# A multi-block transformer forward pass with stick-breaking attention and gated pooling

A Trainium2 kernel in Tile, and a series of changes to it. Each change is traced through the code, then its result is given.

Weight chunks are loaded by `nc.sync` into `ws` tiles, split by ScalarE and VectorE into high and low float32r parts, and multiplied on TensorE in three terms that accumulate in PSUM. In the first block, pairs of output blocks are formed by seven products of a Strassen-like scheme, which `expand` interleaves with the products of neighbouring groups, while weight sums are built in the staging tiles. Generators started with `self.start` run attention heads, gates, pooling and spills beside the products, resumed by an accounted clock and limited to four side PSUM banks. Activations live in `u` slots of one SBUF pool. Gates and head outputs go to DRAM tiles and are loaded again for the later projections, with tracked dependencies and slot releases ordering the engines.

## The inputs

The reference program's inputs, by name, type and shape:

~~~text
x: float32 [1, 512, 2048]
meta_tokens: float32 [16, 2048]
norm_gain: float32 [1, 2048]
w_in: float32 [1, 2048, 10240]
pool_w: float32 [1, 4, 256, 256]
pool_scale: float32 [1, 1024]
w_attn_up: float32 [1, 1024, 2048]
w_pool_up: float32 [1, 1024, 2048]
w_out: float32 [1, 2048, 2048]
final_gain: float32 [2048]
attn_norm_g_2: float32 [2, 2048]
w_in_2: float32 [2, 2048, 4032]
swa_sinks_2: float32 [2, 16]
q_a_norm_g_2: float32 [2, 384]
kv_a_norm_g_2: float32 [2, 256]
w_q_b_2: float32 [2, 384, 1536]
w_kv_b_2: float32 [2, 256, 2048]
w_out_2: float32 [2, 2048, 2048]
final_norm_g_2: float32 [2048]
~~~

## The kernel

This version passes the check below. Parts that the changes do not touch are left out, as marked.

~~~python
import numpy as np
import concourse.bass as bass
import concourse.tile as tile
from concourse import mybir
F32 = mybir.dt.float32
F32R = mybir.dt.float32r
AF = mybir.ActivationFunctionType
ALU = mybir.AluOpType
AX = mybir.AxisListType
PSUM = bass.MemoryType.PSUM
DRAM = bass.MemoryType.DRAM
P = 128
D = 2048
KT = D // P
S = 512
META = 16
NT = S + META
EPS = 1e-6
CH = 1024
STAGE_BUFS = 6
H_BUFS = 3
L_BUFS = 3
AHEAD = 2
U_BUFS = 77
HALF = META + S // 2
UW = 2 * HALF
EVEN_ODD = [*range(0, KT, 2), *range(1, KT, 2)]
SIDE_BANKS = 4
STEP = 3500
C_ID, C_MASK, C_TRI, C_END = 0, 128, 256, 384
L_COS, L_SIN, L_D, L_END = 0, 512, 1024, 1536
V_NG, V_FG, V_G0, V_G1, V_FG2, V_PS, V_QA, V_KV, V_SK, V_END = 0, 16, 32, 48, 64, 80, 88, 94, 98, 130
ZC0 = [0, 112, 240, 368, 496]
ZW = [512, 400, 272, 144, 16]
ZN = [128, 128, 128, 128, 16]
def mmcost(n):
    return max(108.0, 216.0 * n / 512)
class Unit:
    def __init__(self, chunks, body):
        self.chunks = chunks
        self.body = body
class Job:
    def __init__(self, load=None, src=None, frees=(), half=False):
        self.load, self.src, self.frees, self.half = load, src or self, frees, half
        self.after = self.later = ()
        self.tile = None
        self.w = load.shape[-1] if load is not None else src.w
class Flush:
    pass
class Group:
    def __init__(self, blocks, X, evacs, cols, meta=0):
        self.b, self.X, self.evacs, self.cols, self.meta = blocks, X, evacs, cols, meta
class K:
    def __init__(self, nc, tc, ins, out):
        self.nc, self.tc, self.i, self.out = nc, tc, ins, out
        self.clock = 0.0
        self.gens = []
        self.side_live = 0
        self.hold = None
        self.held = []
    def U(self, name, dt=F32):
        return self.up.tile([P, UW], dt, tag="u", name=name)
    def UR(self, name):
        return self.U(name, F32R)
    def small(self, name):
        return self.smp.tile([P, 4], F32, tag="sm", name=name)
    def bank(self, name):
        return self.pp.tile([P, 512], F32, tag="b", name=name)
    def side_bank(self, name):
        self.side_live += 1
        return self.bank(name)
    def done(self, n=1):
        self.side_live -= n
    def start(self, gen, ready=0.0):
        g = [gen, self.clock + ready, 0, False]
        self.gens.append(g)
        return g
    def advance(self, g):
        try:
            cost, delay, need = next(g[0])
            self.clock += cost
            g[1] = self.clock + delay
# ... lines 83 to 92 left out
    def need(self, *gs):
        for g in gs:
            while not g[3]:
                if self.side_live + g[2] > SIDE_BANKS:
                    others = [x for x in self.gens if x is not g]
                    self.advance(others[0])
                else:
                    self.advance(g)
    def run(self, plan):
        plan = self.expand(plan)
        self.jobs = []
        for u in plan:
            if isinstance(u, Unit):
                for c in u.chunks:
                    if not isinstance(c, Job):
                        c = Job(load=c[0], half=True) if isinstance(c, tuple) else Job(load=c)
                        c.frees = (c,)
                    self.jobs.append(c)
        self.ci = self.si = self.di = self.raw = 0
        self.late = ()
        self.split_w = {}
        for u in plan:
            if isinstance(u, Unit):
                for cost in u.body():
                    self.clock += cost
# ... lines 118 to 121 left out
    def fetch(self, n):
        while self.di < min(n, len(self.jobs)):
            j = self.jobs[self.di]
            if j.load is not None:
                if self.raw >= STAGE_BUFS:
                    break
                self.raw += 1
                t = j.tile = self.wp.tile([P, CH], F32, tag="ws", bufs=STAGE_BUFS, name="ws")
                cuts = [0, 256, j.w] if self.di == 0 else [0, j.w]
                for a, b in zip(cuts, cuts[1:]):
                    self.nc.sync.dma_start(t[:, a:b], j.load[:, a:b])
            self.di += 1
    def ahead(self, n):
        n = min(n, len(self.jobs))
        while self.si < n:
            j = self.jobs[self.si]
            late = self.late
            self.late = j.later
            self.fetch(self.si + 1 + 3 * bool(j.after or late))
            t, w = j.src.tile, j.w
            h = self.wp.tile([P, CH], F32R, tag="wh", bufs=H_BUFS, name="wh")
            if j.half:
                h3 = h.rearrange("p (k c) -> p k c", c=P)
                t3 = t[:, :w].rearrange("p (k c) -> p k c", c=64)
                self.nc.scalar.copy(h3[:, :, :64], t3)
                self.nc.vector.tensor_tensor(h3[:, :, 64:], t3, h3[:, :, :64].bitcast(F32), ALU.subtract)
                l = None
            else:
                l = self.wp.tile([P, CH], F32R, tag="wl", bufs=L_BUFS, name="wl")
                cuts = [0, 256, w] if self.si == 0 else [0, w]
                for a, b in zip(cuts, cuts[1:]):
                    self.nc.scalar.copy(h[:, a:b], t[:, a:b])
                    self.nc.vector.tensor_tensor(l[:, a:b], t[:, a:b], h[:, a:b].bitcast(F32), ALU.subtract)
                    if self.si == 0 and a == 0:
                        self.first()
            self.split_w[self.si] = (h, l)
            self.raw -= len(j.frees)
            for x, y in j.after:
                self.nc.vector.tensor_tensor(x.tile[:, :w], x.tile[:, :w], y.tile[:, :w], ALU.add)
            for x, y in late:
                self.nc.gpsimd.dma_start(x.tile[:, :w], y, accum_op=ALU.add)
            self.si += 1
    def chunk(self):
        self.ahead(self.ci + 1 + AHEAD)
        self.fetch(self.si + STAGE_BUFS)
        w = self.split_w.pop(self.ci)
        self.ci += 1
        return w
    def expand(self, plan):
        out, left, mid = [], [], []
        for n, u in enumerate(plan):
            if isinstance(u, Group):
                p1, p2, q5, p3, p6, p7, q4 = self.products(u)
                x3, x7, x4 = [[x] for x in left] or ([], [], [])
                if isinstance(plan[n + 1], Flush):
                    out += [p1, *x3, *x7, *mid, q5, *x4, p6, p3, p7, p2, q4]
                else:
                    out += [p1, *x3, *x7, p2, q5, *x4, *mid, p6]
                left, mid = [p3, p7, q4], []
            elif isinstance(u, Flush):
                left = []
            elif left and isinstance(u, Unit):
                mid.append(u)
            else:
                out.append(u)
        return out
    def products(self, g):
        nc = self.nc
        b11, b21, b12, b22 = g.b
        st = {}
        lo, mid, hi = g.cols
        lom = lo - g.meta
        p1, p2, p6, p3 = Job(load=b11), Job(load=b21), Job(load=b22), Job(load=b12)
        q5, p7, q4 = Job(src=p1), Job(src=p3, frees=(p3,)), Job(src=p1, frees=(p1,))
        p2.frees = (p2,)
        p3.frees = (p6,)
        p6.src, p3.src = p1, p6
        p1.later = ((p1, b12),)
        q5.after = ((p1, p6),)
        p6.later = ((p3, b22), (p1, b21))
        job = {"p1": p1, "p2": p2, "p3": p3, "q5": q5, "p6": p6, "p7": p7, "q4": q4}
        def product(key, op, region, first, after):
            c0, c1 = (mid, hi) if op in ("A22", "S1", "S3") else (lom if key in ("p1", "p2", "p3", "p6") else lo, mid)
            def body():
                wh, wl = self.chunk()
                if first:
                    st[region] = self.bank("g" + region)
                o = st[region][:, c0 - lom:c1 - lom] if c0 < mid else st[region][:, lo - lom:mid - lom]
                mm = nc.tensor.matmul
                nj = len(g.X)
                for part in range(2):
                    for n in range(nj):
                        xh, xl, oh, ol = g.X[n][op]
                        xh, xl = xh[:, oh + c0:oh + c1], xl[:, ol + c0:ol + c1]
                        sl = slice(n * P, n * P + P)
                        if part == 0:
                            mm(o, wh[:, sl], xh, start=first and n == 0, stop=False, skip_group_check=True)
                            mm(o, wh[:, sl], xl, start=False, stop=False, skip_group_check=True)
                        else:
                            mm(o, wl[:, sl], xh, start=False, stop=n == nj - 1, skip_group_check=True)
                        if n % 4 == 3 or part == 0 and n % 2:
                            yield 4 * 118
                after(st[region])
            return Unit([job[key]], body)
        wide = slice(0, mid - lom)
        one, two = slice(lom, mid), slice(mid, hi)
        main = slice(lo - lom, mid - lom)
        def after1(a):
            st["y0"], st["y1"] = self.U("y0"), self.U("y1")
            nc.scalar.copy(st["y0"][:, two], a[:, main])
            if g.meta:
                nc.scalar.copy(st["y0"][:, hi:hi + g.meta], a[:, :g.meta])
        def after2(a):
            nc.scalar.copy(st["y0"][:, one], a[:, wide])
        def after5(c):
            nc.vector.tensor_tensor(st["y1"][:, two], c[:, main], st["y0"][:, two], ALU.subtract)
        def after6(b):
            y = st["y1"]
            nc.vector.tensor_tensor(y[:, lo:mid], b[:, main], st["y0"][:, two], ALU.add)
            if g.meta:
                nc.vector.tensor_tensor(y[:, lom:lo], b[:, :g.meta], st["y0"][:, hi:hi + g.meta], ALU.add)
        def after3(c):
            v = st["y1"][:, one]
            nc.vector.tensor_tensor(v, c[:, wide], v, ALU.subtract)
        def after7(b):
            w = st["y1"][:, two]
            nc.vector.tensor_tensor(w, w, b[:, main], ALU.subtract)
            g.evacs[1](st["y1"])
        def after4(b):
            nc.vector.tensor_tensor(st["y0"][:, two], b[:, main], st["y0"][:, two], ALU.add)
            g.evacs[0](st["y0"])
        return (product("p1", "A11", "a", True, after1), product("p2", "A12", "a", False, after2),
                product("q5", "S1", "c", True, after5), product("p3", "S4", "c", False, after3),
                product("p6", "S2", "b", True, after6), product("p7", "S3", "b", False, after7),
                product("q4", "A22", "b", False, after4))
    def mm3(self, out, a, b, start, stop, skip=False):
# ... lines 258 to 261 left out
        mm(out, al, bh, start=False, stop=stop, skip_group_check=skip)
    def low(self, l, src, h, eng=None):
        (eng or self.nc.vector).tensor_tensor(l, src, h.bitcast(F32), ALU.subtract)
    def split(self, h, l, src, eng=None):
        self.nc.scalar.copy(h, src)
        self.low(l, src, h, eng)
# ... lines 268 to 298 left out
    def release(self):
# ... lines 300 to 303 left out
        self.held.clear()
    def unit(self, src, rhs, evac, ntok=S, lo=0, kts=None, pre=None):
        nk = src.shape[-1] // P
        kts = kts or list(range(nk))
        chunks = [src[:, c:min(c + CH, nk * P)] for c in range(0, nk * P, CH)]
        def body():
            if pre:
                pre()
            if ntok <= 512:
                b = self.bank("pm")
                outs = [(b[:, :ntok], lo, lo + ntok)]
            else:
                h = ntok // 2
                b = [self.bank("pm"), self.bank("pm2")]
                outs = [(b[0][:, :h], lo, lo + h), (b[1][:, :h], lo + h, lo + ntok)]
            for c in range(len(chunks)):
                w = self.chunk()
                yield from self.gemm(w, kts[c * 8:c * 8 + 8], rhs, outs, c == 0, c == len(chunks) - 1)
            self.evacuate(evac, b)
# ... lines 323 to 325 left out
        def body():
            bs = [self.bank("pm") for _ in srcs]
            for c in range(2):
                for n, b in enumerate(bs):
                    w = self.chunk()
                    yield from self.gemm(w, kts[c * 8:c * 8 + 8], rhs, [(b[:, :S], lo, lo + S)], c == 0, c == 1)
                    if c == 1:
                        self.evacuate(evacs[n], b)
# ... lines 334 to 367 left out
    def halves(self, acc, n):
        h, l = self.UR("ach"), self.UR("acl")
        self.split(h[:, :n], l[:, :n], acc[:, :n])
        return [h, l]
# ... lines 372 to 384 left out
    def build(self):
        nc, tc, i = self.nc, self.tc, self.i
        with tc.tile_pool(name="cst", bufs=1) as cp, tc.tile_pool(name="wp", bufs=1, reuse_waits="tile") as self.wp, \
                tc.tile_pool(name="up", bufs=U_BUFS, reuse_waits="tile") as self.up, \
                tc.tile_pool(name="smp", bufs=16, reuse_waits="tile") as self.smp, \
                tc.tile_pool(name="pp", bufs=8, space=PSUM, reuse_waits="tile") as self.pp, \
                tc.tile_pool(name="dp", bufs=1, space=DRAM) as self.dp, tc.manual_schedule():
            nc.scalar.preload_act_table_set("natural_log_exp_and_others")
            self.vec = cp.tile([P, V_END], F32, name="vec")
            self.cst = cp.tile([P, C_TRI], F32, name="cst")
            self.ident = self.cst[:, C_ID:C_ID + P]
            self.maskneg = self.cst[:, C_MASK:C_MASK + P]
            self.ones = cp.tile([P, P], F32, name="ones")
            nc.vector.memset(self.ones, 1.0)
            self.trir = cp.tile([P, 2 * P], F32R, name="trir")
            self.rsb = cp.tile([P, NT], F32, name="rsb")
            self.v4 = [cp.tile([16, 2, P], F32R, name=f"v4_{n}") for n in range(2)]
            self.xs = [self.dp.tile([KT, P, S], F32, name=f"xs{n}") for n in range(2)]
            self.smd = self.dp.tile([2 * KT, P, S], F32, name="smd")
            self.oad = [self.dp.tile([8, P, S], F32, name=f"oad{n}") for n in range(2)]
            self.opd = [self.dp.tile([8, P, S], F32, name=f"opd{n}") for n in range(2)]
# ... lines 406 to 410 left out
    def vcol(self, base, n):
        return self.vec[:, base + n:base + n + 1]
    def block1(self, plan):
# ... lines 414 to 483 left out
        def build3():
            self.need(st["build"])
            for j, b in enumerate(b3):
                h, l = self.X[2 * j]
                c = slice(HALF, NT)
                self.split(h[:, c], l[:, c], b[:, c])
            self.X.clear()
        X = self.X
        XS = self.XS = []
        b3 = []
        hd = [dict() for _ in range(8)]
        self.oa, self.op = [None] * 8, [None] * 8
        def wt(n):
            return i["w_in"][n]
        def rs_mult(y, c=1.0, lo=META):
            nc.vector.scalar_tensor_tensor(y[:, lo:NT], y[:, lo:NT], c, self.rsb[:, lo:NT], ALU.mult, ALU.mult)
        def gate_gen(y, done):
            yield 0, 0, 0
            e, p = self.U("sg"), y[:, META:NT]
            nc.vector.tensor_scalar(e[:, :S], p, -80.0, None, ALU.max)
            yield 0, 1500, 0
# ... lines 505 to 509 left out
            yield 0, 1500, 0
            nc.gpsimd.tensor_tensor(e[:, :S], p, e[:, :S], ALU.mult)
            done(e)
        def ev_gate(d, key):
            def f(y):
                rs_mult(y)
                d["g", key] = self.start(gate_gen(y, lambda e: d.__setitem__(key, e)), 1500)
            return f
        def split_gen(y, lo, done, eng=None):
            yield 0, 0, 0
            h, l = self.UR("eh"), self.UR("el")
            nc.scalar.copy(h[:, :NT - lo], y[:, lo:NT])
            yield 0, 1000, 0
            self.low(l[:, :NT - lo], y[:, lo:NT], h[:, :NT - lo], eng)
            done((h, l))
        def ev_q(d):
            def f(y):
                rs_mult(y, P ** -0.5)
                d["gq"] = self.start(split_gen(y, META, lambda r: d.__setitem__("q", r)), 1500)
            return f
        def ev_k(d):
            def f(y):
                rs_mult(y, 1.0, 0)
                def done(r):
                    d["k"] = r
                    self.need(d["gq"])
                    d["gen"] = self.start(self.stick(d))
                self.start(split_gen(y, 0, done, nc.gpsimd), 1500)
            return f
        def ev_v(d):
            def f(y):
                rs_mult(y, 1.0, 0)
                d["v"] = y
            return f
        def group(n0, n1, evacs, meta=0):
            blocks = [i["w_in"][n][:, c:c + CH] for n in (n0, n1) for c in (0, CH)]
            return Group(blocks, XS, evacs, (META, HALF, NT), meta)
        def sig(n, p):
            self.start(sig_gen(n, p), 1500)
        def sig_gen(n, p):
            yield 0, 0, 0
            e = self.U("sg")
            nc.vector.tensor_scalar(e[:, :S], p, -80.0, None, ALU.max)
            yield 0, 1500, 0
            nc.scalar.activation(e[:, :S], e[:, :S], AF.Exp, scale=-1.0)
            yield 0, 500, 0
            nc.scalar.activation(e[:, :S], e[:, :S], AF.Ln, bias=1.0)
            yield 0, 500, 0
            nc.scalar.activation(e[:, :S], e[:, :S], AF.Exp, scale=-1.0)
            nc.scalar.dma_start(self.smd[n], e[:, :S])
        def ev_m(n):
            def f(b):
                p = self.U("p")
                nc.vector.tensor_tensor(p[:, :S], b, self.rsb[:, META:NT], ALU.mult)
                sig(n, p[:, :S])
            return f
        def sv_m(n):
            def f(y):
                rs_mult(y)
                sig(n, y[:, META:NT])
            return f
        us, gps, ug = {}, {}, {}
        def ev_u(t):
            def f(u):
                rs_mult(u, 1.0, 0)
                ug[t] = self.start(pool_gen(t, u), 1500)
            return f
        def pool_gen(t, u):
# ... lines 578 to 581 left out
            while k < w:
                nx = self.U("win")
                lo = META - w + 2 * k
                nc.gpsimd.tensor_tensor(nx[:, lo:NT], cur[:, lo:NT], cur[:, lo - k:NT - k], ALU.add)
                cur, k = nx, 2 * k
                yield 0, 1400, 0
            pl = self.U("pl")
            nc.vector.scalar_tensor_tensor(pl[:, :S], cur[:, META:NT], 1.0 / w, u[:, META:NT], ALU.mult, ALU.subtract)
            yield 0, 1000, 0
            h, l = self.UR("plh"), self.UR("pll")
            nc.scalar.copy(h[:, :S], pl[:, :S])
            yield 0, 1000, 0
            self.low(l[:, :S], pl[:, :S], h[:, :S])
            us[t] = (h, l)
        def spill_gen(t, src, dst):
            yield 0, 0, 0
            h, l = self.UR("sph"), self.UR("spl")
            nc.scalar.copy(h[:, :S], src[:, :S])
            nc.scalar.dma_start(dst[0][t], h[:, :S].bitcast(F32))
            yield 0, 1000, 0
            self.low(l[:, :S], src[:, :S], h[:, :S])
            yield 0, 1500, 0
            nc.scalar.dma_start(dst[1][t], l[:, :S].bitcast(F32))
        def mix(g):
            chunks = [i["w_pl"][g]]
            def body():
                w = self.chunk()
                self.need(ug.pop(2 * g), ug.pop(2 * g + 1), gps["g", 2 * g], gps["g", 2 * g + 1])
                rhs = [us.pop(2 * g), us.pop(2 * g + 1)]
                for e in range(2):
                    b = self.bank("pm")
                    yield from self.gemm(w, [0, 1], rhs, [(b, 0, S)], True, True, off=e * P, stride=2 * P)
                    t = 2 * g + e
                    o = self.U("opf")
                    nc.vector.scalar_tensor_tensor(o[:, :S], b, self.vcol(V_PS, t), gps.pop(t)[:, :S], ALU.mult, ALU.mult)
                    self.start(spill_gen(t, o, self.opd), 1500)
            return Unit(chunks, body)
        def reload(dst, src, ts):
            def f():
                for t in ts:
                    h, l = dst[t] = self.UR("rh"), self.UR("rl")
                    nc.sync.dma_start(h[:, :S].bitcast(F32), src[0][t])
                    nc.sync.dma_start(l[:, :S].bitcast(F32), src[1][t])
            return f
        self.spill_gen = spill_gen
        NP = 8
        plan.append(load)
        plan.append(self.pair_unit([wt(48), wt(49)], X, [ev_m(0), ev_m(1)], lo=META, kts=EVEN_ODD))
        for n in range(2, NP):
            plan.append(self.unit(wt(48 + n), X, ev_m(n), lo=META, kts=EVEN_ODD))
        plan.append(build3)
        def gate_group(n):
            return [group(48 + n, 49 + n, (sv_m(n), sv_m(n + 1)))]
        ms_ = iter(range(NP, 2 * KT, 2))
        rest = []
        for g in range(4):
            a, b = 2 * g, 2 * g + 1
            rest.append([group(40 + a, 41 + a, (ev_gate(gps, a), ev_gate(gps, b))),
                         group(32 + a, 33 + a, (ev_u(a), ev_u(b)), META)])
            rest.append([x for _ in range(3) for x in gate_group(next(ms_))])
        rest[7].insert(2, reload(self.oa, self.oad, range(3)))
        for h in range(8):
            d = hd[h]
            d["n"] = h
            plan.append(group(h, 24 + h, (ev_q(d), ev_gate(d, "gs"))))
            if h % 2:
                plan.append(mix(h // 2))
            plan.append(group(8 + h, 16 + h, (ev_k(d), ev_v(d)), META))
            plan += rest[h]
        def attention_done():
            self.need(*list(self.gens))
            reload(self.oa, self.oad, range(3, 8))()
        plan.append(Flush())
        plan.append(XS.clear)
        plan.append(attention_done)
        merged = [None] * KT
        sm = {}
        def pre_s(base, n):
            def f():
                for j in ([0, 1] if n == 0 else [n + 1] if n + 1 < KT else []):
                    sm[base + j] = self.U("sm")
                    nc.sync.dma_start(sm[base + j][:, :S], self.smd[base + j])
            return f
        def ev_ya(n):
            def f(b):
                merged[n] = self.U("mg")
                nc.vector.tensor_tensor(merged[n][:, :S], b, sm.pop(n)[:, :S], ALU.mult)
            return f
        for n in range(KT):
            plan.append(self.unit(i["w_au"][n], self.oa, ev_ya(n), pre=pre_s(0, n)))
            if n in (3, 7):
                plan.append(reload(self.op, self.opd, range(n - 3, n + 1)))
        ms = []
        def ev_yp(n):
            def f(b):
                if n == 0:
                    self.oa.clear()
                t, mg = self.U("yp"), merged[n]
                nc.vector.tensor_tensor(t[:, :S], b, sm.pop(KT + n)[:, :S], ALU.mult)
                nc.vector.tensor_tensor(t[:, :S], t[:, :S], mg[:, :S], ALU.add)
                h, l = self.UR("mh"), self.UR("ml")
                self.split(h[:, :S], l[:, :S], t[:, :S])
                ms.append((h, l))
                merged[n] = None
            return f
        for n in range(KT):
            plan.append(self.unit(i["w_pu"][n], self.op, ev_yp(n), pre=pre_s(KT, n)))
        acc = {}
        def ev_out(n):
            def f(b):
                if n == 0:
                    self.op.clear()
                    acc[0], acc[1] = self.U("acc1"), self.U("acc2")
                xr, hs, fg = xres.pop(n), self.U("hs"), self.U("fgx")
                nc.vector.tensor_tensor(hs[:, :S], b, xr[:, :S], ALU.add)
                nc.scalar.activation(fg[:, :S], hs[:, :S], AF.Copy, scale=self.vcol(V_FG, n))
                nc.sync.dma_start(self.xs[0][n], fg[:, :S])
                h, l = self.UR("xh"), self.UR("xl")
                g = self.vcol(V_G0, n)
                nc.scalar.activation(h[:, :S], fg[:, :S], AF.Copy, scale=g)
                nc.vector.scalar_tensor_tensor(l[:, :S], fg[:, :S], g, h[:, :S].bitcast(F32), ALU.mult, ALU.subtract)
                for a, t in ((0, hs), (1, fg)):
                    sq = self.U("sq")
                    nc.scalar.activation(sq[:, :S], t[:, :S], AF.Square)
                    self.addto(acc[a], sq, S, n == 0)
                self.X.append((h, l))
            return f
        xres = {}
        def pre_x(n):
            def f():
                xres[n] = self.U("xr")
                nc.sync.dma_start(xres[n][:, :S], i["xT"][n][:, META:])
            return f
        for n in range(KT):
            plan.append(self.unit(i["w_out"][n], ms, ev_out(n), pre=pre_x(n)))
        def rms2():
            ms.clear()
            self.norm = self.hold = self.start(self.rms_both(acc))
        plan.append(rms2)
    def rms_both(self, acc):
# ... lines 722 to 726 left out
        for a, o, e in ((hs[0], ms, EPS), (hs[1], m2, None)):
            for ps, lo, hi in self.colsum(a, S, "pms", self.trir[:, P:]):
                if e:
                    nc.vector.tensor_scalar(o[:, :S], ps, -1.0 / D, e, ALU.mult, ALU.add)
                else:
                    nc.vector.tensor_scalar(o[:, :S], ps, -1.0 / D, None, ALU.mult)
                self.done()
        self.rs1 = self.U("rs1")[:, :S]
        yield from self.rsqrt(ms, self.rs1, S, 4 * mmcost(S))
        nc.vector.tensor_tensor(m2[:, :S], m2[:, :S], self.rs1, ALU.mult)
        nc.vector.tensor_tensor(m2[:, :S], m2[:, :S], self.rs1, ALU.mult)
        nc.vector.tensor_scalar(m2[:, :S], m2[:, :S], EPS, None, ALU.add)
        yield from self.rsqrt(m2, r2, S)
        nc.vector.tensor_tensor(self.rsb[:, :S], r2[:, :S], self.rs1, ALU.mult)
        acc.clear()
    def stick(self, d):
        nc = self.nc
        mm = nc.tensor.matmul
        q, k, v = d.pop("q"), d.pop("k"), d.pop("v")
        yield 0, 3000, 1
        self.need(d["g", "gs"])
        z, sp, am, cum, spf, spa, af = {}, {}, {}, {}, {}, {}, {}
        rest = [self.UR("sph"), self.UR("spl")], [self.UR("ah"), self.UR("al")], [self.UR("ch"), self.UR("cl")]
        off = {2: 0, 3: 272, 4: 416}
        def place(which, b):
            if b >= 2:
                return [t[:ZN[b], off[b]:off[b] + ZW[b]] for t in rest[which]]
            return [t[:, :ZW[b]] for t in (self.UR("sh"), self.UR("sl"))]
        def mask(t, b):
            dw = min(112 if b == 0 else P, ZW[b])
            base = META if b == 0 else 0
            nc.gpsimd.affine_select(t[:ZN[b], :dw], t[:ZN[b], :dw], [[1, dw]], ALU.is_gt, 0.0, base=base, channel_multiplier=-1)
        def scores(b):
            nb, w, c0 = ZN[b], ZW[b], ZC0[b]
            z[b] = self.side_bank("z")
            o = z[b][:nb, :w]
            ks, qs = slice(b * P, b * P + nb), slice(c0, S)
            self.mm3(o, (k[0][:, ks], k[1][:, ks]), (q[0][:, qs], q[1][:, qs]), True, True, True)
            a = spa[b] = self.U("spa")[:nb, :w]
            nc.scalar.activation(a, o, AF.Abs)
            nc.scalar.activation(a, a, AF.Exp, scale=-1.0)
            nc.scalar.activation(a, a, AF.Ln, bias=1.0)
            return 3 * mmcost(w)
        def soft(b):
            nb, w = ZN[b], ZW[b]
            s = spf[b] = spa.pop(b)
            nc.vector.scalar_tensor_tensor(s, z[b][:nb, :w], 0.0, s, ALU.max, ALU.add)
            mask(s, b)
            return 0
        def halves(b):
            s = spf[b]
            sp[b] = place(0, b)
            self.split(sp[b][0], sp[b][1], s)
            if b == 4:
                cum[4] = sp[4]
            elif b:
                n2 = ZN[b + 1]
                nc.gpsimd.tensor_tensor(s[:n2, P:], s[:n2, P:], spf.pop(b + 1), ALU.add)
            return 0
        def later(b):
            cum[b] = place(2, b)
            self.split(cum[b][0], cum[b][1], spf[b])
            return 0
        def weights(b):
            nb, w = ZN[b], ZW[b]
            o = z.pop(b)
            c = 0
            parts = [(sp.pop(b), b, self.trir[:nb, :nb])]
            if b < 4:
                parts.insert(0, (cum.pop(b + 1), b + 1, self.trir[:ZN[b + 1], P:P + nb]))
            for t, b2, lhs in parts:
                lo = ZC0[b2] - ZC0[b]
# ... lines 799 to 804 left out
            nc.scalar.activation(a, o[:nb, :w], AF.Exp)
            self.done()
            mask(a, b)
            return c
        def probs(b):
            am[b] = place(1, b)
            self.split(am[b][0], am[b][1], af.pop(b))
            return 0
        W, Z = weights, scores
        for ops, need in (
            (((Z, 4), (Z, 3)), 1),
            (((soft, 4), (soft, 3), (Z, 2)), 1),
            (((halves, 4), (halves, 3), (soft, 2), (Z, 1)), 0),
            (((later, 3), (halves, 2), (soft, 1)), 0),
            (((later, 2), (halves, 1), (W, 4), (W, 3)), 1),
            (((later, 1), (Z, 0), (probs, 4), (probs, 3)), 0),
            (((W, 2), (soft, 0)), 0),
            (((W, 1), (halves, 0), (probs, 2)), 0),
            (((probs, 1),), 0),
            (((W, 0),), 0),
            (((probs, 0),), 2),
        ):
            c = 0
            for f, b in ops:
                c += f(b)
            yield c, STEP, need
        k = q = None
        ps, p4 = self.side_bank("pv"), self.side_bank("pv4")
        for b in range(4):
            nc.tensor.transpose(ps[:, b * P:b * P + P], v[:, b * P:b * P + P], self.ident)
        nc.tensor.transpose(p4[:16, :P], v[:, 4 * P:NT], self.ident)
        vh, vl = self.UR("vh"), self.UR("vl")
        nc.scalar.copy(vh[:, :S], ps)
        self.low(vl[:, :S], ps, vh[:, :S])
        v4 = self.v4[d["n"] % 2]
        nc.scalar.copy(v4[:, 0], p4[:16, :P])
        self.low(v4[:, 1], p4[:16, :P], v4[:, 0])
        del v
        self.done(2)
        yield 5 * 109, 3500, 1
        spf.clear()
        rest[0].clear()
        rest[2].clear()
        o = self.side_bank("o")
        c = 0
        for n, (x, y) in enumerate(((0, 0), (0, 1), (1, 0))):
            for b in range(5):
                vv = v4[:, x] if b == 4 else (vh, vl)[x][:, b * P:b * P + P]
                mm(o[:, ZC0[b]:S], vv, am[b][y], start=n == 0 and b == 0, stop=n == 2 and b == 4, skip_group_check=True)
                c += mmcost(ZW[b])
        t = self.U("of")
        nc.vector.tensor_tensor(t[:, :S], o, d.pop("gs")[:, :S], ALU.mult)
        self.done()
        yield c, 1500, 0
        yield from self.spill_gen(d["n"], t, self.oad)
    def layer(self, plan, l):
        nc, i = self.nc, self.i
        X = self.X
# ... lines 863 to 873 left out
        def ev_ka(b):
            t = scaled(b, "kf")
            st["K"] = []
            for kv in range(2):
                hh, ll = self.UR("khh"), self.UR("kll")
                src = t[64 * kv:64 * kv + 64, :S]
                own, oth = slice(64 * kv, 64 * kv + 64), slice(64 - 64 * kv, 128 - 64 * kv)
                nc.scalar.copy(hh[own, :S], src)
                nc.scalar.copy(hh[oth, :S], src)
                self.low(ll[own, :S], src, hh[own, :S])
                self.low(ll[oth, :S], src, hh[own, :S])
                st["K"].append((hh, ll))
        def ev_va(b):
            st["gv"] = self.start(va_gen(scaled(b, "vf")))
        def va_gen(t):
            yield 0, 8000, 1
            ps = self.side_bank("pvt")
            for n in range(4):
                nc.tensor.transpose(ps[:, n * P:n * P + P], t[:, n * P:n * P + P], self.ident)
            p3 = ps.rearrange("p (a c) -> p a c", a=4)
            st["V"] = []
            for kv in range(2):
                h = self.UR("vh")
                h3 = h[:, :S].rearrange("p (a c) -> p a c", a=4)
                src = p3[:, :, 64 * kv:64 * kv + 64]
                nc.scalar.copy(h3[:, :, :64], src)
                self.low(h3[:, :, 64:], src, h3[:, :, :64])
                st["V"].append(h)
            self.done()
            yield 4 * 109, 0, 0
        def stack(t):
            sa, sb = self.UR("sa"), self.UR("sb")
            nc.scalar.copy(sa[:64, :S], t[:64, :S])
            nc.scalar.copy(sb[64:, :S], t[64:, :S])
            self.low(sa[64:, :S], t[:64, :S], sa[:64, :S])
            self.low(sb[:64, :S], t[64:, :S], sb[64:, :S])
            return sa, sb
        qs = {}
        self.ya = ya = []
        def ev_qa(n):
            def f(b):
                qs[n] = stack(scaled(b, "qf", 64 ** -0.5))
            return f
# ... lines 917 to 922 left out
            def f(b):
                self.need(st["gv"])
                self.swa_last = self.start(self.swa(l, n, qs.pop(n), gate(b), st["K"][n // 4], st["V"][n // 4], ya), 3000)
            return f
        def constants(**which):
            def f():
                for name, c in which.items():
                    t = self.U("lc")
                    nc.sync.dma_start(t[:, :S], i["lay"][:, c:c + S])
                    setattr(self, name, t)
# ... lines 933 to 942 left out
            def f(b):
                t = scaled(b, "cf")
                if n == 0:
                    accs[key] = self.U("cacc")
                sq = self.U("sq")
                nc.scalar.activation(sq[:, :S], t[:, :S], AF.Square)
                self.addto(accs[key], sq, S, n == 0)
                cf[key].append(t)
                if last:
                    st["g" + key] = self.start(norm_c(key))
# ... lines 953 to 982 left out
            def body():
                b = self.bank("pm")
                for c in range(2):
                    w = self.chunk()[0]
                    for n in range(8):
                        for p in range(2):
                            mm = nc.tensor.matmul
                            mm(b, w[:, n * P:n * P + P], X[8 * c + n][p][:, :S], start=c + n + p == 0, stop=c + n + p == 9)
                        yield 2 * mmcost(S)
                rs_ready()
                x, t = self.U("krf"), self.U("krt")
                nc.scalar.copy(t[:64, :S], b[64:])
                nc.vector.tensor_tensor(x[:64, :S], b[:64], t[:64, :S], ALU.add)
                nc.vector.tensor_tensor(x[:64, :S], x[:64, :S], self.rsb[:64, :S], ALU.mult)
                def use(r):
                    h, lo = self.UR("krh"), self.UR("krl")
                    nc.scalar.copy(h[:64, :S], r[:64, :S])
                    nc.scalar.copy(h[64:, :S], r[:64, :S])
                    self.low(lo[:64, :S], r[:64, :S], h[:64, :S])
                    self.low(lo[64:, :S], r[:64, :S], h[:64, :S])
                    st["KR"] = (h, lo)
                st["gr"] = self.start(rope(x, 64, use))
# ... lines 1005 to 1013 left out
            def f(b):
                gb[n] = gate(b)
# ... lines 1016 to 1022 left out
            def f(b):
                nc.scalar.copy(hh[:, :S], b)
                self.low(ll[:, :S], b, hh[:, :S])
# ... lines 1026 to 1040 left out
                def use(r):
                    d["qr"] = stack(r)
# ... lines 1043 to 1083 left out
            def f(b):
                xr = xres.pop(n)
                part[n] = self.U("part")
                nc.vector.tensor_tensor(part[n][:, :S], b, xr[:, :S], ALU.add)
# ... lines 1088 to 1090 left out
            def f():
                for j in ([0, 1] if n == 0 else [n + 1] if n + 1 < KT else []):
                    xr = xres[j] = self.U("xr")
                    nc.sync.dma_start(xr[:, :S], self.xs[l][j])
                    if l == 0:
                        nc.gpsimd.tensor_tensor(xr[:, :S], xr[:, :S], self.rs1, ALU.mult)
# ... lines 1097 to 1118 left out
            def f(b):
                if n == 0:
                    acc[0] = self.U("xacc")
                x = self.U("x1")
                nc.vector.tensor_tensor(x[:, :S], b, part.pop(n)[:, :S], ALU.add)
                sq = self.U("sq")
                nc.scalar.activation(sq[:, :S], x[:, :S], AF.Square)
                self.addto(acc[0], sq, S, n == 0)
                nc.sync.dma_start(self.xs[1][n], x[:, :S])
                h, lo = self.UR("xh"), self.UR("xl")
                g = self.vcol(V_G1, n)
                nc.scalar.activation(h[:, :S], x[:, :S], AF.Copy, scale=g)
                nc.vector.scalar_tensor_tensor(lo[:, :S], x[:, :S], g, h[:, :S].bitcast(F32), ALU.mult, ALU.subtract)
                X.append((h, lo))
# ... lines 1133 to 1136 left out
            def end():
                ybl.clear()
                self.norm = self.hold = self.start(self.rms_gen(acc.pop(0), S, D, self.rsb))
            plan.append(end)
            return
        H = S // 2
        NL = H_BUFS
        xg, kept, rests = {}, {}, []
        def ev_last(n, lo, hi):
            def f(b):
                if n == 0:
                    acc[0] = self.U("xacc")
                w = hi - lo
                x, sq = self.U("x2"), self.U("sq")
                nc.vector.tensor_tensor(x[:, :w], b[:, :w], part[n][:, lo:hi], ALU.add)
                def rest():
                    yield 0, 1200, 0
                    nc.scalar.activation(sq[:, :w], x[:, :w], AF.Square)
                    if n == 0:
                        nc.gpsimd.tensor_copy(acc[0][:, lo:hi], sq[:, :w])
                    elif n < KT - 1:
                        nc.gpsimd.tensor_tensor(acc[0][:, lo:hi], acc[0][:, lo:hi], sq[:, :w], ALU.add)
                    for t in range(lo // H, hi // H):
                        key = n // 2, t
                        if key not in xg:
                            xg[key] = self.U("xg")
                        c = t * H - lo
                        nc.scalar.activation(xg[key][:, n % 2 * H:n % 2 * H + H], x[:, c:c + H], AF.Copy, scale=self.vcol(V_FG2, n))
                rests.append(self.start(rest()))
                if n == KT - 1:
                    self.need(*rests)
                    g = self.start(finish(lo // H, [acc[0][:, lo:hi], sq]))
                    if hi == S:
                        self.need(g)
            return f
        def store(t, n, x):
            dst = self.out[2 * n:2 * n + 2].rearrange("a p c -> p a c")[:, :, t * H:t * H + H]
            (nc.sync, nc.scalar)[n % 2].dma_start(dst, x[:, :S].rearrange("p (a c) -> p a c", a=2))
# ... lines 1175 to 1191 left out
            def body():
                if not t:
                    kept[n] = self.chunk()
                b = self.bank("pm")
                yield from self.gemm(kept[n], range(8), ybl, [(b[:, :H], t * H, t * H + H)], True, True)
                ev_last(n, t * H, t * H + H)(b)
# ... lines 1198 to 1365 left out
def layouts(v):
    c = np.ascontiguousarray
    f = np.float32
    def coltiles(w, n):
        k = w.shape[0] // P
        return c(w[:, :n * P].reshape(k, P, n, P).transpose(2, 1, 0, 3).reshape(n, P, k * P))
    def cols(g):
        return g.reshape(-1, P).T
# ... lines 1374 to 1419 left out
    lay[:, L_COS:L_COS + S] = np.tile(cs, (4, 1))
# ... lines 1421 to 1423 left out
def kernel(**inputs):
# ... lines 1425 to 1428 left out
    ins = {n: nc.dram_tensor(n, t.shape, mybir.dt.from_np(t.dtype), kind="ExternalInput").ap() for n, t in arrays.items()}
    out = nc.dram_tensor("out", (KT, P, S), F32, kind="ExternalOutput").ap()
# ... lines 1431 to 1436 left out
~~~

## The check

Each version is built for the chip and then run in the instruction-level simulator with its race detector on. The run must end, and the outputs must be finite and agree with the reference within bounds. A version can fail by a data race (a PSUM bank conflict among them), a semaphore race, a deadlock, NaN or inf, wrong values, a read of memory that it has not written, or a refusal by the build. The simulator fills memory that was never written with NaN and refuses most reads of bytes that still belong to an earlier tile. Tile gives a tile its slot at its first write; tiles of one tag take their slots in the order in which the code first writes them, while other ready work may be reordered; a deadlock over slots is found when the kernel is built.

## Change 1, to the kernel above

~~~diff
--- before.py
+++ after.py
@@ -17,16 +17,16 @@
 NT = S + META
 EPS = 1e-6
 CH = 1024
-STAGE_BUFS = 6
+STAGE_BUFS = 4
 H_BUFS = 3
 L_BUFS = 3
 AHEAD = 2
-U_BUFS = 77
+U_BUFS = 81
 HALF = META + S // 2
 UW = 2 * HALF
 EVEN_ODD = [*range(0, KT, 2), *range(1, KT, 2)]
 SIDE_BANKS = 4
-STEP = 3500
+STEP = 4000
 C_ID, C_MASK, C_TRI, C_END = 0, 128, 256, 384
 L_COS, L_SIN, L_D, L_END = 0, 512, 1024, 1536
 V_NG, V_FG, V_G0, V_G1, V_FG2, V_PS, V_QA, V_KV, V_SK, V_END = 0, 16, 32, 48, 64, 80, 88, 94, 98, 130
@@ -46,7 +46,8 @@
         self.tile = None
         self.w = load.shape[-1] if load is not None else src.w
 class Flush:
-    pass
+    def __init__(self, unit):
+        self.unit = unit
 class Group:
     def __init__(self, blocks, X, evacs, cols, meta=0):
         self.b, self.X, self.evacs, self.cols, self.meta = blocks, X, evacs, cols, meta
@@ -137,7 +138,7 @@
             j = self.jobs[self.si]
             late = self.late
             self.late = j.later
-            self.fetch(self.si + 1 + 3 * bool(j.after or late))
+            self.fetch(self.si + 1 + 2 * bool(j.after or late))
             t, w = j.src.tile, j.w
             h = self.wp.tile([P, CH], F32R, tag="wh", bufs=H_BUFS, name="wh")
             if j.half:
@@ -173,12 +174,11 @@
             if isinstance(u, Group):
                 p1, p2, q5, p3, p6, p7, q4 = self.products(u)
                 x3, x7, x4 = [[x] for x in left] or ([], [], [])
-                if isinstance(plan[n + 1], Flush):
-                    out += [p1, *x3, *x7, *mid, q5, *x4, p6, p3, p7, p2, q4]
-                else:
-                    out += [p1, *x3, *x7, p2, q5, *x4, *mid, p6]
+                out += [p1, *x3, *x7, *mid, p2, q5, *x4, p6]
                 left, mid = [p3, p7, q4], []
             elif isinstance(u, Flush):
+                p3, p7, q4 = left
+                out += [p3, p7, u.unit, q4]
                 left = []
             elif left and isinstance(u, Unit):
                 mid.append(u)
@@ -636,22 +636,22 @@
         rest = []
         for g in range(4):
             a, b = 2 * g, 2 * g + 1
-            rest.append([group(40 + a, 41 + a, (ev_gate(gps, a), ev_gate(gps, b))),
-                         group(32 + a, 33 + a, (ev_u(a), ev_u(b)), META)])
-            rest.append([x for _ in range(3) for x in gate_group(next(ms_))])
-        rest[7].insert(2, reload(self.oa, self.oad, range(3)))
+            rest.append(gate_group(next(ms_)) + gate_group(next(ms_)))
+            rest.append([group(32 + a, 33 + a, (ev_u(a), ev_u(b)), META),
+                         group(40 + a, 41 + a, (ev_gate(gps, a), ev_gate(gps, b)))])
+            if g == 3:
+                rest[-1].append(reload(self.oa, self.oad, range(4)))
+            rest[-1] += gate_group(next(ms_)) + ([mix(g)] if g < 3 else [])
         for h in range(8):
             d = hd[h]
             d["n"] = h
             plan.append(group(h, 24 + h, (ev_q(d), ev_gate(d, "gs"))))
-            if h % 2:
-                plan.append(mix(h // 2))
             plan.append(group(8 + h, 16 + h, (ev_k(d), ev_v(d)), META))
             plan += rest[h]
         def attention_done():
             self.need(*list(self.gens))
-            reload(self.oa, self.oad, range(3, 8))()
-        plan.append(Flush())
+            reload(self.oa, self.oad, range(4, 8))()
+        plan.append(Flush(mix(3)))
         plan.append(XS.clear)
         plan.append(attention_done)
         merged = [None] * KT
@@ -743,8 +743,21 @@
         nc = self.nc
         mm = nc.tensor.matmul
         q, k, v = d.pop("q"), d.pop("k"), d.pop("v")
-        yield 0, 3000, 1
+        yield 0, 3000, 2
         self.need(d["g", "gs"])
+        ps, p4 = self.side_bank("pv"), self.side_bank("pv4")
+        for b in range(4):
+            nc.tensor.transpose(ps[:, b * P:b * P + P], v[:, b * P:b * P + P], self.ident)
+        nc.tensor.transpose(p4[:16, :P], v[:, 4 * P:NT], self.ident)
+        vh, vl = self.UR("vh"), self.UR("vl")
+        nc.scalar.copy(vh[:, :S], ps)
+        self.low(vl[:, :S], ps, vh[:, :S])
+        v4 = self.v4[d["n"] % 2]
+        nc.scalar.copy(v4[:, 0], p4[:16, :P])
+        self.low(v4[:, 1], p4[:16, :P], v4[:, 0])
+        del v
+        self.done(2)
+        yield 5 * 109, 3000, 1
         z, sp, am, cum, spf, spa, af = {}, {}, {}, {}, {}, {}, {}
         rest = [self.UR("sph"), self.UR("spl")], [self.UR("ah"), self.UR("al")], [self.UR("ch"), self.UR("cl")]
         off = {2: 0, 3: 272, 4: 416}
@@ -822,26 +835,14 @@
             (((W, 1), (halves, 0), (probs, 2)), 0),
             (((probs, 1),), 0),
             (((W, 0),), 0),
-            (((probs, 0),), 2),
+            (((probs, 0),), 1),
         ):
             c = 0
             for f, b in ops:
                 c += f(b)
             yield c, STEP, need
         k = q = None
-        ps, p4 = self.side_bank("pv"), self.side_bank("pv4")
-        for b in range(4):
-            nc.tensor.transpose(ps[:, b * P:b * P + P], v[:, b * P:b * P + P], self.ident)
-        nc.tensor.transpose(p4[:16, :P], v[:, 4 * P:NT], self.ident)
-        vh, vl = self.UR("vh"), self.UR("vl")
-        nc.scalar.copy(vh[:, :S], ps)
-        self.low(vl[:, :S], ps, vh[:, :S])
-        v4 = self.v4[d["n"] % 2]
-        nc.scalar.copy(v4[:, 0], p4[:16, :P])
-        self.low(v4[:, 1], p4[:16, :P], v4[:, 0])
-        del v
-        self.done(2)
-        yield 5 * 109, 3500, 1
+        yield 0, 1500, 1
         spf.clear()
         rest[0].clear()
         rest[2].clear()
~~~

The change shrinks staging to four tiles, adds four `u` slots, reorders group products, moves each `mix` later, transposes V at the start of `stick` and reloads four heads early. Two things are to be checked: whether every tile named in `after` and `later` is fetched before its add with `raw` capped at 4, and whether 81 `u` slots cover every tile live at once.

`expand` orders a group as p1, the earlier p3 and p7, p2, q5, the earlier q4, p6. `q5.after` names `p6`, two jobs on. `p6.later` is applied at the next job, the following p1 (for the last group, `p3` itself), and names `p3`, at most one job on. `self.fetch(self.si + 1 + 2 * bool(j.after or late))` reaches both. The tiles to be staged there are at most the earlier p1, p1 and p6 at q5, and p1, p6, the next p1 and p3 at `p6.later`, so a cap of four suffices.

The early `reload` runs after p6 of gate group 46/47. Each of the 8 `XS` entries needs h and l of four 272-column and three 256-column operands: 3712 columns, 7 tiles of 544, so 56. Eight products of 6 × 472 since head 7's `ev_k` exceed the 16500 of delay before the third `stick` step. So q and k (4), the gate, `vh`, `vl`, three `spa`, `sph` and `spl` are live: 12. `y0`, `y1`, one pooled pair, and the other pool input and its window add 6.

That is 74, leaving seven slots for eight tiles. Head 3's `rl` waits. The operands outlive the next `y0`, the stick needs `ch`, the pool its next `win`, the gates `sg`. All are first written behind `rl`, so nothing is released.

Verdict: it deadlocks.

Result: the version deadlocked.

~~~text
DeadlockException: Deadlock detected!
Tile rl_10404 (needed by I-10406, InstDMACopy from kernel.py::624) is waiting for a slot of tag 'u' of pool 'up' (bufs=81); all of that tag's slots are held by eh_10081, eh_9851, el_10082, el_9852, plh_10368, pll_10369, rh_10391, rh_10395, rh_10399, rh_10403, rl_10392, rl_10396, rl_10400, s4_476, s4_534, s4_582, s4_641, s4_687, s4_732, s4_780, s4_823, sg_9728, sh_472, sh_530, sh_578, sh_637, sh_683, sh_728, sh_776, sh_819, sl_473, sl_531, sl_579, sl_638, sl_684, sl_729, sl_777, sl_820, spa_10212, spa_10276, spa_10340, sph_10194, spl_10195, vh_10154, vl_10155, win_10384, xh_136, xh_142, xh_146, [cut]
If the tiles on a line above must be live at the same time, raise bufs= for their tag or give some of them another tag.
  line 1432, in kernel: with tile.TileContext(nc) as tc:
~~~

## Change 2, to the kernel above

~~~diff
--- before.py
+++ after.py
@@ -26,7 +26,7 @@
 UW = 2 * HALF
 EVEN_ODD = [*range(0, KT, 2), *range(1, KT, 2)]
 SIDE_BANKS = 4
-STEP = 3500
+STEP = 4000
 C_ID, C_MASK, C_TRI, C_END = 0, 128, 256, 384
 L_COS, L_SIN, L_D, L_END = 0, 512, 1024, 1536
 V_NG, V_FG, V_G0, V_G1, V_FG2, V_PS, V_QA, V_KV, V_SK, V_END = 0, 16, 32, 48, 64, 80, 88, 94, 98, 130
@@ -46,7 +46,8 @@
         self.tile = None
         self.w = load.shape[-1] if load is not None else src.w
 class Flush:
-    pass
+    def __init__(self, unit):
+        self.unit = unit
 class Group:
     def __init__(self, blocks, X, evacs, cols, meta=0):
         self.b, self.X, self.evacs, self.cols, self.meta = blocks, X, evacs, cols, meta
@@ -137,7 +138,7 @@
             j = self.jobs[self.si]
             late = self.late
             self.late = j.later
-            self.fetch(self.si + 1 + 3 * bool(j.after or late))
+            self.fetch(self.si + 1 + 2 * bool(j.after or late))
             t, w = j.src.tile, j.w
             h = self.wp.tile([P, CH], F32R, tag="wh", bufs=H_BUFS, name="wh")
             if j.half:
@@ -173,12 +174,11 @@
             if isinstance(u, Group):
                 p1, p2, q5, p3, p6, p7, q4 = self.products(u)
                 x3, x7, x4 = [[x] for x in left] or ([], [], [])
-                if isinstance(plan[n + 1], Flush):
-                    out += [p1, *x3, *x7, *mid, q5, *x4, p6, p3, p7, p2, q4]
-                else:
-                    out += [p1, *x3, *x7, p2, q5, *x4, *mid, p6]
+                out += [p1, *x3, *x7, *mid, p2, q5, *x4, p6]
                 left, mid = [p3, p7, q4], []
             elif isinstance(u, Flush):
+                p3, p7, q4 = left
+                out += [p3, p7, u.unit, q4]
                 left = []
             elif left and isinstance(u, Unit):
                 mid.append(u)
@@ -636,22 +636,22 @@
         rest = []
         for g in range(4):
             a, b = 2 * g, 2 * g + 1
-            rest.append([group(40 + a, 41 + a, (ev_gate(gps, a), ev_gate(gps, b))),
-                         group(32 + a, 33 + a, (ev_u(a), ev_u(b)), META)])
-            rest.append([x for _ in range(3) for x in gate_group(next(ms_))])
-        rest[7].insert(2, reload(self.oa, self.oad, range(3)))
+            rest.append(gate_group(next(ms_)) + gate_group(next(ms_)))
+            rest.append([group(32 + a, 33 + a, (ev_u(a), ev_u(b)), META),
+                         group(40 + a, 41 + a, (ev_gate(gps, a), ev_gate(gps, b)))])
+            if g == 3:
+                rest[-1].append(reload(self.oa, self.oad, range(6)))
+            rest[-1] += gate_group(next(ms_)) + ([mix(g)] if g < 3 else [])
         for h in range(8):
             d = hd[h]
             d["n"] = h
             plan.append(group(h, 24 + h, (ev_q(d), ev_gate(d, "gs"))))
-            if h % 2:
-                plan.append(mix(h // 2))
             plan.append(group(8 + h, 16 + h, (ev_k(d), ev_v(d)), META))
             plan += rest[h]
         def attention_done():
             self.need(*list(self.gens))
-            reload(self.oa, self.oad, range(3, 8))()
-        plan.append(Flush())
+            reload(self.oa, self.oad, range(6, 8))()
+        plan.append(Flush(mix(3)))
         plan.append(XS.clear)
         plan.append(attention_done)
         merged = [None] * KT
@@ -743,8 +743,21 @@
         nc = self.nc
         mm = nc.tensor.matmul
         q, k, v = d.pop("q"), d.pop("k"), d.pop("v")
-        yield 0, 3000, 1
+        yield 0, 3000, 2
         self.need(d["g", "gs"])
+        ps, p4 = self.side_bank("pv"), self.side_bank("pv4")
+        for b in range(4):
+            nc.tensor.transpose(ps[:, b * P:b * P + P], v[:, b * P:b * P + P], self.ident)
+        nc.tensor.transpose(p4[:16, :P], v[:, 4 * P:NT], self.ident)
+        vh, vl = self.UR("vh"), self.UR("vl")
+        nc.scalar.copy(vh[:, :S], ps)
+        self.low(vl[:, :S], ps, vh[:, :S])
+        v4 = self.v4[d["n"] % 2]
+        nc.scalar.copy(v4[:, 0], p4[:16, :P])
+        self.low(v4[:, 1], p4[:16, :P], v4[:, 0])
+        del v
+        self.done(2)
+        yield 5 * 109, 3000, 1
         z, sp, am, cum, spf, spa, af = {}, {}, {}, {}, {}, {}, {}
         rest = [self.UR("sph"), self.UR("spl")], [self.UR("ah"), self.UR("al")], [self.UR("ch"), self.UR("cl")]
         off = {2: 0, 3: 272, 4: 416}
@@ -822,26 +835,14 @@
             (((W, 1), (halves, 0), (probs, 2)), 0),
             (((probs, 1),), 0),
             (((W, 0),), 0),
-            (((probs, 0),), 2),
+            (((probs, 0),), 1),
         ):
             c = 0
             for f, b in ops:
                 c += f(b)
             yield c, STEP, need
         k = q = None
-        ps, p4 = self.side_bank("pv"), self.side_bank("pv4")
-        for b in range(4):
-            nc.tensor.transpose(ps[:, b * P:b * P + P], v[:, b * P:b * P + P], self.ident)
-        nc.tensor.transpose(p4[:16, :P], v[:, 4 * P:NT], self.ident)
-        vh, vl = self.UR("vh"), self.UR("vl")
-        nc.scalar.copy(vh[:, :S], ps)
-        self.low(vl[:, :S], ps, vh[:, :S])
-        v4 = self.v4[d["n"] % 2]
-        nc.scalar.copy(v4[:, 0], p4[:16, :P])
-        self.low(v4[:, 1], p4[:16, :P], v4[:, 0])
-        del v
-        self.done(2)
-        yield 5 * 109, 3500, 1
+        yield 0, 1500, 1
         spf.clear()
         rest[0].clear()
         rest[2].clear()
~~~

The change reorders group products, shortens the fetch reach, moves each `mix` later, transposes V at the start of `stick` and reloads six heads before the last gate group. Two things are to be checked: whether 77 `u` slots hold the twelve early `reload` tiles beside everything else live, and whether `spill_gen` has written heads 0 to 5 of `self.oad` before that `reload` reads them.

`rest[-1].append(reload(self.oa, self.oad, range(6)))` takes effect after p6 of gate group 46/47. Each of the 8 `XS` entries needs h and l of four 272-column and three 256-column operands, 3712 columns, hence 7 tiles of 544: 56 slots until the last products. Head 7's stick has passed its third step and holds q and k (4), its gate, `vh`, `vl`, three `spa`, `sph` and `spl`: 12. The group's `y0` and `y1`, one pooled pair, and the other pool input with its window make 6 more.

So 74 of 77 slots are taken and three remain for twelve tiles. Head 0's pair and head 1's `rh` fill them, and head 1's `rl` waits. These loads are read only by `w_au`. The last group's `y0`, the stick's `ch`, the pool's next `win` and the gates' `sg` must be written before any holder is finished, and they come behind `rl` in the tag. The circle is closed.

Head 5's `ev_k` lies ten groups earlier, about 198000 on the clock, against some 58000 of delays in its stick. Its spill is therefore traced first, and the ordering of `self.oad` holds; the slots alone stop the build.

Verdict: it deadlocks.

Result: the version deadlocked.

~~~text
DeadlockException: Deadlock detected!
Tile rl_10400 (needed by I-10402, InstDMACopy from kernel.py::624) is waiting for a slot of tag 'u' of pool 'up' (bufs=77); all of that tag's slots are held by eh_10085, eh_9855, el_10086, el_9856, plh_10372, pll_10373, rh_10395, rh_10399, rl_10396, s4_480, s4_538, s4_586, s4_645, s4_691, s4_734, s4_782, s4_827, sg_9730, sh_476, sh_534, sh_582, sh_641, sh_687, sh_730, sh_778, sh_823, sl_477, sl_535, sl_583, sl_642, sl_688, sl_731, sl_779, sl_824, spa_10216, spa_10278, spa_10344, sph_10198, spl_10199, vh_10156, vl_10157, win_10388, xh_136, xh_142, xh_146, xh_150, xh_154, xh_158, xh_162, xh_166, [cut]
If the tiles on a line above must be live at the same time, raise bufs= for their tag or give some of them another tag.
  line 1432, in kernel: with tile.TileContext(nc) as tc:
~~~

## Change 3, to the kernel above

~~~diff
--- before.py
+++ after.py
@@ -17,16 +17,16 @@
 NT = S + META
 EPS = 1e-6
 CH = 1024
-STAGE_BUFS = 6
+STAGE_BUFS = 5
 H_BUFS = 3
 L_BUFS = 3
 AHEAD = 2
-U_BUFS = 77
+U_BUFS = 79
 HALF = META + S // 2
 UW = 2 * HALF
 EVEN_ODD = [*range(0, KT, 2), *range(1, KT, 2)]
 SIDE_BANKS = 4
-STEP = 3500
+STEP = 2500
 C_ID, C_MASK, C_TRI, C_END = 0, 128, 256, 384
 L_COS, L_SIN, L_D, L_END = 0, 512, 1024, 1536
 V_NG, V_FG, V_G0, V_G1, V_FG2, V_PS, V_QA, V_KV, V_SK, V_END = 0, 16, 32, 48, 64, 80, 88, 94, 98, 130
@@ -46,7 +46,8 @@
         self.tile = None
         self.w = load.shape[-1] if load is not None else src.w
 class Flush:
-    pass
+    def __init__(self, unit):
+        self.unit = unit
 class Group:
     def __init__(self, blocks, X, evacs, cols, meta=0):
         self.b, self.X, self.evacs, self.cols, self.meta = blocks, X, evacs, cols, meta
@@ -556,7 +557,7 @@
             nc.scalar.activation(e[:, :S], e[:, :S], AF.Ln, bias=1.0)
             yield 0, 500, 0
             nc.scalar.activation(e[:, :S], e[:, :S], AF.Exp, scale=-1.0)
-            nc.scalar.dma_start(self.smd[n], e[:, :S])
+            nc.sync.dma_start(self.smd[n], e[:, :S])
         def ev_m(n):
             def f(b):
                 p = self.U("p")
@@ -597,11 +598,10 @@
             yield 0, 0, 0
             h, l = self.UR("sph"), self.UR("spl")
             nc.scalar.copy(h[:, :S], src[:, :S])
-            nc.scalar.dma_start(dst[0][t], h[:, :S].bitcast(F32))
+            nc.sync.dma_start(dst[0][t], h[:, :S].bitcast(F32))
             yield 0, 1000, 0
             self.low(l[:, :S], src[:, :S], h[:, :S])
-            yield 0, 1500, 0
-            nc.scalar.dma_start(dst[1][t], l[:, :S].bitcast(F32))
+            nc.sync.dma_start(dst[1][t], l[:, :S].bitcast(F32))
         def mix(g):
             chunks = [i["w_pl"][g]]
             def body():
@@ -636,22 +636,22 @@
         rest = []
         for g in range(4):
             a, b = 2 * g, 2 * g + 1
-            rest.append([group(40 + a, 41 + a, (ev_gate(gps, a), ev_gate(gps, b))),
-                         group(32 + a, 33 + a, (ev_u(a), ev_u(b)), META)])
-            rest.append([x for _ in range(3) for x in gate_group(next(ms_))])
-        rest[7].insert(2, reload(self.oa, self.oad, range(3)))
+            rest.append([group(32 + a, 33 + a, (ev_u(a), ev_u(b)), META)])
+            rest.append(gate_group(next(ms_)))
+            rest.append([group(40 + a, 41 + a, (ev_gate(gps, a), ev_gate(gps, b)))])
+            rest.append(gate_group(next(ms_)))
+            rest.append(gate_group(next(ms_)) + ([mix(g)] if g < 3 else []))
         for h in range(8):
             d = hd[h]
             d["n"] = h
             plan.append(group(h, 24 + h, (ev_q(d), ev_gate(d, "gs"))))
-            if h % 2:
-                plan.append(mix(h // 2))
             plan.append(group(8 + h, 16 + h, (ev_k(d), ev_v(d)), META))
-            plan += rest[h]
+            for x in rest[h * 5 // 2:(h + 1) * 5 // 2]:
+                plan += x
         def attention_done():
             self.need(*list(self.gens))
-            reload(self.oa, self.oad, range(3, 8))()
-        plan.append(Flush())
+            reload(self.oa, self.oad, range(8))()
+        plan.append(Flush(mix(3)))
         plan.append(XS.clear)
         plan.append(attention_done)
         merged = [None] * KT
@@ -743,8 +743,21 @@
         nc = self.nc
         mm = nc.tensor.matmul
         q, k, v = d.pop("q"), d.pop("k"), d.pop("v")
-        yield 0, 3000, 1
+        yield 0, 3000, 2
         self.need(d["g", "gs"])
+        ps, p4 = self.side_bank("pv"), self.side_bank("pv4")
+        for b in range(4):
+            nc.tensor.transpose(ps[:, b * P:b * P + P], v[:, b * P:b * P + P], self.ident)
+        nc.tensor.transpose(p4[:16, :P], v[:, 4 * P:NT], self.ident)
+        vh, vl = self.UR("vh"), self.UR("vl")
+        nc.scalar.copy(vh[:, :S], ps)
+        self.low(vl[:, :S], ps, vh[:, :S])
+        v4 = self.v4[d["n"] % 2]
+        nc.scalar.copy(v4[:, 0], p4[:16, :P])
+        self.low(v4[:, 1], p4[:16, :P], v4[:, 0])
+        del v
+        self.done(2)
+        yield 5 * 109, 3000, 1
         z, sp, am, cum, spf, spa, af = {}, {}, {}, {}, {}, {}, {}
         rest = [self.UR("sph"), self.UR("spl")], [self.UR("ah"), self.UR("al")], [self.UR("ch"), self.UR("cl")]
         off = {2: 0, 3: 272, 4: 416}
@@ -776,7 +789,7 @@
         def halves(b):
             s = spf[b]
             sp[b] = place(0, b)
-            self.split(sp[b][0], sp[b][1], s)
+            self.split(sp[b][0], sp[b][1], s, nc.gpsimd if b < 2 else None)
             if b == 4:
                 cum[4] = sp[4]
             elif b:
@@ -822,26 +835,14 @@
             (((W, 1), (halves, 0), (probs, 2)), 0),
             (((probs, 1),), 0),
             (((W, 0),), 0),
-            (((probs, 0),), 2),
+            (((probs, 0),), 1),
         ):
             c = 0
             for f, b in ops:
                 c += f(b)
             yield c, STEP, need
         k = q = None
-        ps, p4 = self.side_bank("pv"), self.side_bank("pv4")
-        for b in range(4):
-            nc.tensor.transpose(ps[:, b * P:b * P + P], v[:, b * P:b * P + P], self.ident)
-        nc.tensor.transpose(p4[:16, :P], v[:, 4 * P:NT], self.ident)
-        vh, vl = self.UR("vh"), self.UR("vl")
-        nc.scalar.copy(vh[:, :S], ps)
-        self.low(vl[:, :S], ps, vh[:, :S])
-        v4 = self.v4[d["n"] % 2]
-        nc.scalar.copy(v4[:, 0], p4[:16, :P])
-        self.low(v4[:, 1], p4[:16, :P], v4[:, 0])
-        del v
-        self.done(2)
-        yield 5 * 109, 3500, 1
+        yield 0, 1500, 1
         spf.clear()
         rest[0].clear()
         rest[2].clear()
~~~

The change redistributes groups over heads, gives `Flush` a unit, moves spill stores to `nc.sync`, transposes V first in `stick`, and resizes the staging and `u` pools. Two things are to be checked: whether all eight `self.oad` heads are written before `attention_done` reloads them, and whether `expand` emits the unit held by `Flush`, so that `mix(3)` writes its tiles of `self.opd`.

`stick` ends with `yield from self.spill_gen(d["n"], t, self.oad)`, which issues the stores of both parts before the generator finishes. Head 7 takes `rest[17:20]`, three gate groups after its k group, so its stick has been started by then. `attention_done` calls `self.need(*list(self.gens))` before `reload(self.oa, self.oad, range(8))`. All eight heads are stored in code order before their loads, and the dependency on the DRAM tile makes each load wait.

`Flush(mix(3))` stores its argument in `self.unit`. In `expand`, however, the branch `elif isinstance(u, Flush):` still contains only `left = []`, and the last group takes the `isinstance(plan[n + 1], Flush)` branch, which emits seven products of its own and nothing else of the flush. `rest` adds `mix(g)` only for g < 3.

So the body of `mix(3)` is never run, and `spill_gen` is never started on `self.opd` for t = 6 and 7. After unit n = 7, `plan.append(reload(self.op, self.opd, range(n - 3, n + 1)))` loads tiles 4 to 7. Tile 6 of `self.opd[0]`, 128 × 512 elements, was never written and is all NaN. A chip would feed stale DRAM into `w_pu`.

Verdict: it produces NaN or inf.

Result: the version produced NaN or inf.

~~~text
NonfiniteError: opd0_88 has 65536 nan elements, 100%
~~~

## Change 4, to the kernel above

~~~diff
--- before.py
+++ after.py
@@ -17,16 +17,16 @@
 NT = S + META
 EPS = 1e-6
 CH = 1024
-STAGE_BUFS = 6
+STAGE_BUFS = 5
 H_BUFS = 3
 L_BUFS = 3
 AHEAD = 2
-U_BUFS = 77
+U_BUFS = 79
 HALF = META + S // 2
 UW = 2 * HALF
 EVEN_ODD = [*range(0, KT, 2), *range(1, KT, 2)]
 SIDE_BANKS = 4
-STEP = 3500
+STEP = 2500
 C_ID, C_MASK, C_TRI, C_END = 0, 128, 256, 384
 L_COS, L_SIN, L_D, L_END = 0, 512, 1024, 1536
 V_NG, V_FG, V_G0, V_G1, V_FG2, V_PS, V_QA, V_KV, V_SK, V_END = 0, 16, 32, 48, 64, 80, 88, 94, 98, 130
@@ -46,7 +46,8 @@
         self.tile = None
         self.w = load.shape[-1] if load is not None else src.w
 class Flush:
-    pass
+    def __init__(self, unit):
+        self.unit = unit
 class Group:
     def __init__(self, blocks, X, evacs, cols, meta=0):
         self.b, self.X, self.evacs, self.cols, self.meta = blocks, X, evacs, cols, meta
@@ -137,7 +138,7 @@
             j = self.jobs[self.si]
             late = self.late
             self.late = j.later
-            self.fetch(self.si + 1 + 3 * bool(j.after or late))
+            self.fetch(self.si + 1 + 2 * bool(j.after or late))
             t, w = j.src.tile, j.w
             h = self.wp.tile([P, CH], F32R, tag="wh", bufs=H_BUFS, name="wh")
             if j.half:
@@ -173,12 +174,11 @@
             if isinstance(u, Group):
                 p1, p2, q5, p3, p6, p7, q4 = self.products(u)
                 x3, x7, x4 = [[x] for x in left] or ([], [], [])
-                if isinstance(plan[n + 1], Flush):
-                    out += [p1, *x3, *x7, *mid, q5, *x4, p6, p3, p7, p2, q4]
-                else:
-                    out += [p1, *x3, *x7, p2, q5, *x4, *mid, p6]
+                out += [p1, *x3, *x7, *mid, p2, q5, *x4, p6]
                 left, mid = [p3, p7, q4], []
             elif isinstance(u, Flush):
+                p3, p7, q4 = left
+                out += [p3, p7, u.unit, q4]
                 left = []
             elif left and isinstance(u, Unit):
                 mid.append(u)
@@ -556,7 +556,7 @@
             nc.scalar.activation(e[:, :S], e[:, :S], AF.Ln, bias=1.0)
             yield 0, 500, 0
             nc.scalar.activation(e[:, :S], e[:, :S], AF.Exp, scale=-1.0)
-            nc.scalar.dma_start(self.smd[n], e[:, :S])
+            nc.sync.dma_start(self.smd[n], e[:, :S])
         def ev_m(n):
             def f(b):
                 p = self.U("p")
@@ -644,14 +644,13 @@
             d = hd[h]
             d["n"] = h
             plan.append(group(h, 24 + h, (ev_q(d), ev_gate(d, "gs"))))
-            if h % 2:
-                plan.append(mix(h // 2))
             plan.append(group(8 + h, 16 + h, (ev_k(d), ev_v(d)), META))
-            plan += rest[h]
+            for x in rest[h * 5 // 2:(h + 1) * 5 // 2]:
+                plan += x
         def attention_done():
             self.need(*list(self.gens))
-            reload(self.oa, self.oad, range(3, 8))()
-        plan.append(Flush())
+            reload(self.oa, self.oad, range(8))()
+        plan.append(Flush(mix(3)))
         plan.append(XS.clear)
         plan.append(attention_done)
         merged = [None] * KT
@@ -743,8 +742,21 @@
         nc = self.nc
         mm = nc.tensor.matmul
         q, k, v = d.pop("q"), d.pop("k"), d.pop("v")
-        yield 0, 3000, 1
+        yield 0, 3000, 2
         self.need(d["g", "gs"])
+        ps, p4 = self.side_bank("pv"), self.side_bank("pv4")
+        for b in range(4):
+            nc.tensor.transpose(ps[:, b * P:b * P + P], v[:, b * P:b * P + P], self.ident)
+        nc.tensor.transpose(p4[:16, :P], v[:, 4 * P:NT], self.ident)
+        vh, vl = self.UR("vh"), self.UR("vl")
+        nc.scalar.copy(vh[:, :S], ps)
+        self.low(vl[:, :S], ps, vh[:, :S])
+        v4 = self.v4[d["n"] % 2]
+        nc.scalar.copy(v4[:, 0], p4[:16, :P])
+        self.low(v4[:, 1], p4[:16, :P], v4[:, 0])
+        del v
+        self.done(2)
+        yield 5 * 109, 3000, 1
         z, sp, am, cum, spf, spa, af = {}, {}, {}, {}, {}, {}, {}
         rest = [self.UR("sph"), self.UR("spl")], [self.UR("ah"), self.UR("al")], [self.UR("ch"), self.UR("cl")]
         off = {2: 0, 3: 272, 4: 416}
@@ -776,7 +788,7 @@
         def halves(b):
             s = spf[b]
             sp[b] = place(0, b)
-            self.split(sp[b][0], sp[b][1], s)
+            self.split(sp[b][0], sp[b][1], s, nc.gpsimd if b < 2 else None)
             if b == 4:
                 cum[4] = sp[4]
             elif b:
@@ -822,26 +834,14 @@
             (((W, 1), (halves, 0), (probs, 2)), 0),
             (((probs, 1),), 0),
             (((W, 0),), 0),
-            (((probs, 0),), 2),
+            (((probs, 0),), 1),
         ):
             c = 0
             for f, b in ops:
                 c += f(b)
             yield c, STEP, need
         k = q = None
-        ps, p4 = self.side_bank("pv"), self.side_bank("pv4")
-        for b in range(4):
-            nc.tensor.transpose(ps[:, b * P:b * P + P], v[:, b * P:b * P + P], self.ident)
-        nc.tensor.transpose(p4[:16, :P], v[:, 4 * P:NT], self.ident)
-        vh, vl = self.UR("vh"), self.UR("vl")
-        nc.scalar.copy(vh[:, :S], ps)
-        self.low(vl[:, :S], ps, vh[:, :S])
-        v4 = self.v4[d["n"] % 2]
-        nc.scalar.copy(v4[:, 0], p4[:16, :P])
-        self.low(v4[:, 1], p4[:16, :P], v4[:, 0])
-        del v
-        self.done(2)
-        yield 5 * 109, 3500, 1
+        yield 0, 1500, 1
         spf.clear()
         rest[0].clear()
         rest[2].clear()
~~~

The change reorders group products, gives `Flush` a unit, slices `rest` by five halves per head, drops the per-head `mix` line, transposes V first in `stick` and resizes pools. Two things are to be checked: whether the plan runs `mix` for all four groups, so that every tile of `self.opd` is written, and whether the `reload` inside `rest[7]` runs after heads 0 to 2 are spilled.

`rest` has 8 entries and contains no `mix`; the only one left is `Flush(mix(3))`. Tiles 0 to 5 of `self.opd` are never written, which would give NaN in a run, but slots are settled earlier, in the build. `rest[7]` falls in head 3's slice, more than eight groups after head 2's k, so heads 0 to 2 are spilled. `range(8)` reloads them later, so the early tiles have no reader and return their slots.

The slices leave heads 4 to 7 without extra groups. `XS` holds 56 slots (3712 columns per entry, 7 tiles of 544, 8 entries). Pooled pairs and gates 6 and 7, made under head 2, hold 6 until `mix(3)`. Head 4's stick holds q and k (4), gate, `vh`, `vl`, three `spa`, `sph` and `spl`: 12. Head 5's groups already hold four `y` tiles and a gate. That is 79 of 79.

`later(3)` now copies into `ch` on ScalarE and gets no slot. Weight splits queue behind it, so the five `ws` tiles stay held. Its subtraction stops VectorE before `after4`, which keeps `y0` and the group banks. The four `z` banks wait for `weights`, behind `ch`. Nothing is released.

Verdict: it deadlocks.

Result: the version deadlocked.

~~~text
DeadlockException: Deadlock detected!
Tile ws_9095 (needed by I-9096, InstDMACopy from kernel.py::133) is waiting for a slot of tag 'ws' (without tag= or offset=, a tile's tag is its name) of pool 'wp' (bufs=5); all of that tag's slots are held by ws_8602, ws_8793, ws_8828, ws_8864, ws_8961.
[cut]
~~~
